# A change to a kernel

A Trainium2 kernel in raw Bass. Each change is traced through the code before it is run; then its result is given, and at the end why.

## The inputs

From the reference program:

~~~python
D_MODEL = 1024
BATCH = 1
SEQ = 1024
DEPTH = 1
CHUNK = 64
LEFT_CHUNKS = 8
BAND = LEFT_CHUNKS + 1
CONV_WIDTH = D_MODEL // 2
CONV_GROUP = 64
CONV_GROUPS = CONV_WIDTH // CONV_GROUP
CONV_K = 3
HEAD_DIM = 64
N_HEADS = (D_MODEL - CONV_WIDTH) // HEAD_DIM
ATTN_WIDTH = N_HEADS * HEAD_DIM
MIX_WIDTH = CONV_WIDTH + ATTN_WIDTH
IN_COLS = 3 * CONV_WIDTH + 3 * ATTN_WIDTH
REL_CLIP = 128
REL_TABLE = (CHUNK - 1) + REL_CLIP + 1
D_FF = 4 * D_MODEL
EPS = 1e-6
NEG_INF = -1e30
kernel_name = "hybrid_conv_chunkattn_block"
_drawn_inputs = setup_inputs
def setup_inputs(seed: int = 0) -> dict:
    key = jax.random.key(seed)
    ks = jax.random.split(key, 16)
    f32 = jnp.float32
    nrm = lambda k, shp, sc: jax.random.normal(k, shp, f32) * sc
    gain = lambda k, shp: 1.0 + 0.01 * jax.random.normal(k, shp, f32)
    return {
        "x": jax.random.normal(ks[0], (BATCH, SEQ, D_MODEL), f32),
        "norm_mix_g": gain(ks[1], (DEPTH, D_MODEL)),
        "w_in": nrm(ks[2], (DEPTH, D_MODEL, IN_COLS), D_MODEL ** -0.5),
        "conv_w": nrm(ks[3], (DEPTH, CONV_K, CONV_WIDTH), CONV_K ** -0.5),
        "conv_b": nrm(ks[4], (DEPTH, CONV_WIDTH), 0.01),
        "q_norm_g": gain(ks[5], (DEPTH, HEAD_DIM)),
        "k_norm_g": gain(ks[6], (DEPTH, HEAD_DIM)),
        "rel_bias": nrm(ks[7], (DEPTH, N_HEADS, REL_TABLE), 0.1),
        "conv_out_g": gain(ks[8], (DEPTH, CONV_WIDTH)),
        "attn_out_g": gain(ks[9], (DEPTH, ATTN_WIDTH)),
        "w_out": nrm(ks[10], (DEPTH, MIX_WIDTH, D_MODEL), MIX_WIDTH ** -0.5),
        "norm_mlp_g": gain(ks[11], (DEPTH, D_MODEL)),
        "w_mlp_in": nrm(ks[12], (DEPTH, D_MODEL, D_FF), D_MODEL ** -0.5),
        "w_mlp_out": nrm(ks[13], (DEPTH, D_FF, D_MODEL), D_FF ** -0.5),
    }
def setup_inputs(seed=0):
    import zlib
    import numpy as np
    out = dict(_drawn_inputs(seed))
    spreads = {}
    factors = {'norm_mix_g': 3.826,
     'conv_b': 64.0,
     'q_norm_g': 8.0,
     'k_norm_g': 8.0,
     'conv_out_g': 58.037,
     'attn_out_g': 56.689,
     'norm_mlp_g': 36.648,
     'rel_bias': 5.814}
    for name, (base, spread) in spreads.items():
        noise = np.random.default_rng([zlib.crc32(name.encode()), seed]).standard_normal(out[name].shape)
        drawn = base * np.exp(spread * noise) if base else spread * noise
        out[name] = __import__('jax').numpy.asarray(drawn.astype(out[name].dtype))
    for name, factor in factors.items():
        out[name] = (out[name] * factor).astype(out[name].dtype)
    return out
~~~

## The kernel

This version passes the check below. Parts that the changes do not touch are left out, as marked.

~~~python
import concourse.bass as bass
from concourse import mybir
from contextlib import ExitStack
F32 = mybir.dt.float32
F32R = mybir.dt.float32r
ALU = mybir.AluOpType
ACT = mybir.ActivationFunctionType
AX = mybir.AxisListType
P = 128
SEQ = 1024
DM = 1024
FF = 4 * DM
CHUNK = 64
LEFT = 8
CW = DM // 2
HD = 64
NHEAD = CW // HD
# ... lines 18 to 21 left out
NT = SEQ // P
KD = DM // P
HALF = 512
NH2 = SEQ // HALF
NPAIR = CW // P
PAIR = P // HD
MAXB = LEFT * CHUNK // P + 1
BANDW = MAXB * P
# ... lines 30 to 36 left out
W1_AT = {np_: n for n, np_ in enumerate(W1_ORDER)}
# ... lines 38 to 46 left out
HI, LO = 0, 1
# ... lines 48 to 51 left out
def build(nc, x, norm_mix_g, w_in, conv_w, conv_b, q_norm_g, k_norm_g, rel_bias,
          conv_out_g, attn_out_g, w_out, norm_mlp_g, w_mlp_in, w_mlp_out, out):
    ctx = ExitStack()
    with ctx:
        BASE = 16512
        KB = 1024
        RA, RB, RC, RD, RE = (BASE + KB * o for o in (0, 64, 96, 128, 192))
        def plan(at):
            cur = [at]
            def put(name, shape, dt):
                size = 4
                for n in shape[1:]:
                    size *= n
                t = nc.alloc_sbuf_tensor_at(name, list(shape), dt, offset=cur[0])
                cur[0] += (size + 31) // 32 * 32
                return t
            return put, cur
# ... lines 69 to 74 stand in the diff
        h11 = put("h11", [P, 2, HALF], F32)
        h12 = put("h12", [P, HALF], F32)
        h21 = put("h21", [P, HALF], F32)
        h22 = put("h22", [P, HALF], F32)
        hs = put("hs", [P, 4, HALF], F32)
        b11 = put("b11", [P, 4, HALF], F32)
        assert top[0] <= RC
        h = nc.alloc_sbuf_tensor_at("h", [P, NT, DM], F32, offset=RC)
        put, top = plan(RC)
        w1a = put("w1a", [P, 4, 2, 4, P], F32R)
        w1r1 = put("w1r1", [P, KD, 2 * P], F32)
        wsum = put("wsum", [P, 4, 4, P], F32)
        assert top[0] <= RD
        put, top = plan(RC)
        b22 = put("b22", [P, 4, HALF], F32)
        t2 = put("t2", [P, 4, HALF], F32)
        b21 = put("b21", [P, 4, HALF], F32)
# ... lines 92 to 94 left out
        qT = put("qT", [P, 2, SEQ], F32R)
        zs = put("zs", [P, 3, HALF], F32)
# ... lines 97 to 99 left out
        on = put("on", [P, 2, HALF], F32)
        osq = put("osq", [P, HALF], F32)
        assert top[0] <= RD
        wo = nc.alloc_sbuf_tensor_at("wo", [P, KD, 2, DM], F32R, offset=RD)
        xt = nc.alloc_sbuf_tensor_at("xt", [P, 4, 2, 4, HALF], F32R, offset=RD)
        acc = nc.alloc_sbuf_tensor_at("acc", [P, 7, 4, HALF], F32, offset=RD)
        w1h = nc.alloc_sbuf_tensor_at("w1h", [P, 2, KD, SEQ], F32R, offset=RA)
        p1s1 = nc.alloc_sbuf_tensor_at("p1s1", [P, HALF], F32, offset=RA + 40 * KB)
        ring = nc.alloc_sbuf_tensor_at("ring", [P, 2, KD, SEQ], F32R, offset=RA)
        put, top = plan(RD)
        wsl = put("wsl", [P, NSLOT, 2, KD, P], F32R)
        WO_EARLY = NSLOT
        kT = put("kT", [P, 2, SEQ], F32R)
        V = put("V", [P, NT, PAIR, 2, HD], F32R)
# ... lines 114 to 120 left out
        woraw = nc.alloc_sbuf_tensor_at("woraw", [P, 2 * KD, SEQ], F32, offset=RA)
        junk = nc.alloc_sbuf_tensor_at("junk", [P, DM], F32, offset=RD + 52 * KB)
        rb = nc.alloc_sbuf_tensor_at("rb", [NHEAD, NTAB], F32, offset=RD + 57 * KB)
        rev = nc.alloc_sbuf_tensor_at("rev", [NHEAD, REVW], F32, offset=RD + 58 * KB)
        put, top = plan(RE)
        w1r0 = nc.alloc_sbuf_tensor_at("w1r0", [P, KD, 2 * P], F32, offset=RE)
        hraw = nc.alloc_sbuf_tensor_at("hraw", [P, HRING, 2, HALF], F32, offset=RE)
        raw = put("raw", [P, 2, KD * P], F32)
        gB = put("gB", [P, DM], F32)
        ident = put("ident", [P, P], F32)
        ones = put("ones", [P, P], F32R)
        prm_all = put("prm_all", [P, 6, NPAIR], F32)
        prm = put("prm", [P, 6], F32)
        gqk = put("gqk", [P, 2], F32)
        eps = put("eps", [P, 1], F32)
        ssx = put("ssx", [P, NT], F32)
        sdx = put("sdx", [P, NT], F32)
        rsx = put("rsx", [P, NT], F32)
        negm = put("negm", [P, UNITS], F32)
        esum = put("esum", [P, UNITS], F32)
        orl = put("orl", [P, 8], F32)
        oss = put("oss", [P, 8], F32)
        osd = put("osd", [P, 8], F32)
        ors = put("ors", [P, 8], F32)
        vT = put("vT", [P, HALF], F32)
# ... lines 146 to 151 stand in the diff
        W0, W1_, W2_, CB, CG, AG = range(6)
        PJ = ctx.enter_context(nc.psum_tensor("PJ", [P, 2, HALF], F32))
        SC = ctx.enter_context(nc.psum_tensor("SC", [P, 2 * HALF], F32))
        PT = ctx.enter_context(nc.psum_tensor("PT", [P, 2 * HALF], F32))
        OS = ctx.enter_context(nc.psum_tensor("OS", [P, 2 * HALF], F32))
        OB, SS = OS[:, 0:HALF], OS[:, HALF:2 * HALF]
        UP, UQ = OB[:, 0:2 * P].rearrange("p (b c) -> p b c", b=2), OB[:, 2 * P:4 * P]
        PJF = PJ[:, :, :].rearrange("p a c -> p (a c)")
        revd = nc.dram_tensor("revd", [NHEAD, REVW], F32, kind="Internal").ap()
        skewd = nc.dram_tensor("skewd", [NHEAD, P, SKEW], F32, kind="Internal").ap()
        hsave = nc.dram_tensor("hsave", [SEQ, DM], F32, kind="Internal").ap().rearrange("(t p) d -> p t d", p=P)
# ... lines 163 to 169 stand in the diff
        u_done t1_done t2_done t3_done y_done
        sm_done ptlo_done rl_done osc_done osq_done oss_done ors_done on_done
        zs_done sq_done sqh_done hi_done vcopy_done cs_done vhi_done exp_done pthi_done ss_read osd_done
        wohi_done wo_ready woq_ready ymhi_done ym_ready mix_done hadd_done wlast_done
        h_outA h_outB h_outC tt_done st_done w1hi_done w1lo_done q1_done
        p1s_done r11_done u2_done u4_done c12_done c21_done c22_done
        rl11_done rl12_done rl21_done rl22_done h11_done h12_done h21_done h22_done hs_done
        b11_in b12_in b21_in b22_in hh2_done wh2_done hl2_done wl2_done ts_done d2_done dr_done
        acc_in acc_zero fin_done
        """.split()
        s = {n: ctx.enter_context(nc.semaphore(n)) for n in names}
        PRIMED = 3
        def wait_alone(eng, sem, value):
            eng.wait_ge(sem, value)
            eng.sem_inc(s["passed"], 1)
        x_in = [ctx.enter_context(nc.semaphore(f"x_in{i}")) for i in range(NT)]
        raw_in = [ctx.enter_context(nc.semaphore(f"raw_in{i}")) for i in range(2)]
        wor_in = [ctx.enter_context(nc.semaphore(f"wor_in{i}")) for i in range(KD)]
# ... lines 188 to 198 left out
        N_B = NPAIR * NW
# ... lines 200 to 202 left out
        FIRST, SECOND = slice(HALF, SEQ), slice(0, HALF)
        def moving(name, hl, k):
            if name == "P1":
                return actT[:, hl, k, FIRST]
            if name == "P2":
                return actT[:, hl, 4 + k, FIRST]
            if name == "P3":
                return actT[:, hl, 4 + k, SECOND]
            return xt[:, {"P5": 0, "P6": 1, "P7": 2, "P4": 3}[name], hl, k, :]
        def w1_slot(name, hl):
            if name in ("P5", "P3", "P4"):
                a, k = {"P5": (0, 0), "P3": (0, 2), "P4": (1, 0)}[name]
                return w1h[:, a, k + hl, SECOND].rearrange("p (k c) -> p k c", c=P)
            return w1a[:, {"P1": 0, "P2": 1, "P6": 2, "P7": 3}[name], hl]
# ... lines 217 to 224 left out
        BANKS = [(OB, PJ[:, 0], PJ[:, 1]), (SS, SC[:, 0:HALF], SC[:, HALF:SEQ])]
# ... lines 226 to 230 left out
        HIDD = {k: i for i, k in enumerate(("h11", "h21", "h22", "s1", "s2", "s3", "s4"))}
        W2_SRC = {"P1": b11, "P6": t2, "P2": b21, "P5": b11, "P7": b12, "P3": b22, "P4": b21}
        TS_FOR = {"P6": (0, 2), "P5": None, "P7": (4, 5), "P4": (6, 7)}
        SETS = [(PT[:, :], OS[:, :]), (PJF, SC[:, :])]
# ... lines 235 to 238 left out
        def unit_bank(n):
            return (PT, SC)[n % 2]
        def unit_out(n, hl):
            kind, t = UNITS_T[n]
            if kind == "x":
                return actT[:, hl, :, col(t)]
            if kind == "b":
                return actT[:, hl, 4:8, col(t)]
            a = 0 if kind == "u" else 2
            return xt[:, a:a + 2, hl, :, (t - 4) * P:(t - 3) * P]
# ... lines 249 to 260 left out
        def _(sp):
# ... lines 262 to 270 left out
            for i, g in enumerate((q_norm_g, k_norm_g)):
                for r in range(PAIR):
                    sp.dma_start(gqk[r * HD:(r + 1) * HD, i:i + 1], g.rearrange("o d -> d o"),
# ... lines 274 to 278 left out
            sp.wait_ge(s["rev_built"], 3)
            sp.dma_start(revd, rev[:, :]).then_inc(s["rev_out"], 16)
            with sp.Fori(1, NPAIR) as nxt:
                for w in range(2, NW + 2):
                    sp.wait_ge(s["w_ready"], nxt * NW + (w - 1 - NW))
                    load_in(nxt, w % NW, -1 if w < NW else 0)
            for w in range(2, NW):
                sp.wait_ge(s["w_ready"], (NPAIR - 1) * NW + w - 1)
                load_in(NPAIR - 1, w)
            sp.wait_ge(s["proj_done"], PRIMED + (NPAIR - 1) * G + 9)
            for k in range(KD):
# ... lines 290 to 293 left out
            sp.wait_ge(s["w_ready"], N_B)
            load_w1(0)
            for t in range(NT):
                if t == 0:
                    sp.wait_ge(s["sc_done"], NPAIR * UNITS)
                if t == 2:
                    sp.wait_ge(s["qklo_done"], NPAIR * 3)
# ... lines 301 to 316 left out
            def load_w2(tile, b, f, a, sem):
                sp.dma_start(tile[:, :, :], w2_t[b, f, :, :, half(a)]).then_inc(s[sem], 16)
# ... lines 319 to 331 left out
            def load_acc(j):
                sp.dma_start(acc[:, j], hsave[:, 4 * (j // 2):4 * (j // 2) + 4, half(j % 2)]).then_inc(s["acc_in"], 16)
# ... lines 334 to 339 left out
            sp.wait_ge(s["tr_done"], NT + len(UNITS_T))
# ... lines 341 to 377 left out
                                                    (b22, 1, 1, 11, 0, "b22_in"), (b21, 1, 0, 13, 0, "b21_in")):
                    if at == duo_ and b + 1 < NBLK:
                        sp.wait_ge(s["wl2_done"], 14 * b + duo_ + 1)
                        load_w2(tile, b + 1, f, a, sem)
            sp.wait_ge(s["dr_done"], 2 * (NPROD2 - 4))
            sp.dma_start(out_t[:, 0:4, half(0)], acc[:, 0]).then_inc(s["out_written"], 16)
            sp.wait_ge(s["fin_done"], 5)
            sp.dma_start(out_t[:, 4:8, half(1)], acc[:, 3]).then_inc(s["out_written"], 16)
            sp.wait_ge(s["dr_done"], 2 * (NPROD2 - 1))
            sp.dma_start(out_t[:, 0:4, half(1)], acc[:, 1]).then_inc(s["out_written"], 16)
            for p in range(4):
                sp.wait_ge(s["dr_done"], 2 * (NPROD2 - 1) + p + 1)
                sp.dma_start(out_t[:, 4 + p, half(0)], acc[:, 2, p]).then_inc(s["out_written"], 16)
            sp.wait_ge(s["out_written"], 16 * 7)
        @block.gpsimd
        def _(pool):
            nc.gpsimd.memset(ident[:, :], 0.0).then_inc(s["consts"], 1)
# ... lines 395 to 401 stand in the diff
                    wait_alone(pool, s["proj_done"], it * G + (PRIMED + (w + 1 if w >= NSLOT else w - 2)))
                    nc.gpsimd.tensor_copy(wsl[:, sl, HI], raw_k[:, w % 2]).then_inc(s["whi_done"], 1)
                    pool.wait_ge(s["whi_done"], it * NW + (w + 1))
                    nc.gpsimd.tensor_tensor(wsl[:, sl, LO], raw_k[:, w % 2], wsl[:, sl, HI].bitcast(F32),
                                            ALU.subtract).then_inc(s["w_ready"], 1)
                    if w == 2:
                        pool.wait_ge(s["sqh_done"], it * 6 + 2)
# ... lines 409 to 416 stand in the diff
                                        wo[:, k, HI, :].rearrange("p (a c) -> p a c", a=2).bitcast(F32), ALU.subtract
                                        ).then_inc(s["woq_ready"], 1)
            def w1_sum(i, j):
                r = w1_raw(i)
                a11, a12, a21, a22 = r[:, 0:4, 0:P], r[:, 4:8, 0:P], r[:, 0:4, P:2 * P], r[:, 4:8, P:2 * P]
                x0, x1, op = ((a21, a22, ALU.add), (wsum[:, 0], a11, ALU.subtract), (a11, a21, ALU.subtract),
                              (a12, wsum[:, 1], ALU.subtract))[j]
                if j == 0:
                    pool.wait_ge(w1_in[i % 2], 16 * (i // 2 + 1))
                if j in (1, 3):
                    pool.wait_ge(s["st_done"], 4 * i + (1 if j == 1 else 2))
                if i:
                    pool.wait_ge(s["w1lo_done"], W1_AT[(("P5", "P6", "P7", "P3")[j], i - 1)] + 1)
                    if j == 1:
                        pool.wait_ge(s["st_done"], 4 * i)
                nc.gpsimd.tensor_tensor(wsum[:, j], x0, x1, op).then_inc(s["st_done"], 1)
            def w1_lo(n):
                name, i = W1_ORDER[n]
                pool.wait_ge(s["w1hi_done"], n + 1)
                nc.gpsimd.tensor_tensor(w1_slot(name, LO), w1_operand(name, i), w1_slot(name, HI).bitcast(F32), ALU.subtract
                                        ).then_inc(s["w1lo_done"], 1)
            for n, (name, i) in enumerate(W1_ORDER):
# ... lines 439 to 449 left out
            def w2_sum(b, j, d):
                c = slice(2 * d, 2 * d + 2)
                if j == 0:
                    pool.wait_ge(s["b12_in"], 16 * (b + 1))
                    nc.gpsimd.tensor_tensor(b11[:, c], b12[:, c], b11[:, c], ALU.subtract).then_inc(s["ts_done"], 1)
                if j == 1:
# ... lines 456 to 459 left out
                    nc.gpsimd.tensor_tensor(t2[:, c], b22[:, c], b11[:, c], ALU.subtract).then_inc(s["ts_done"], 1)
                if j == 2:
                    nc.gpsimd.tensor_tensor(b12[:, c], b22[:, c], b12[:, c], ALU.subtract).then_inc(s["ts_done"], 1)
                if j == 3:
                    nc.gpsimd.tensor_tensor(b21[:, c], b21[:, c], t2[:, c], ALU.subtract).then_inc(s["ts_done"], 1)
            for n in range(NDUO):
# ... lines 466 to 474 left out
                nc.gpsimd.tensor_tensor(duo(n)[1][LO], W2_SRC[name][:, 2 * d:2 * d + 2], duo(n)[1][HI].bitcast(F32),
                                        ALU.subtract).then_inc(s["wl2_done"], 1)
# ... lines 477 to 483 left out
        REST = (G - NLEAD) * 3 * KD
# ... lines 485 to 493 left out
        def _(act):
            act.sem_inc(s["ss_read"], 2)
            act.dma_start(rb[:, :], rel_bias[0]).then_inc(s["rel_in"], 16)
            act.wait_ge(s["masks_ok"], 3)
            act.activation(osd[:, 0:1], eps[:, 0:1], ACT.Sqrt).then_inc(s["act_warm"], 1)
            def x_stats(t):
                act.wait_ge(x_in[t], 16)
                if t:
                    act.wait_ge(s["ssx_done"], t)
                act.activation(junk[:, :], xin[:, t, :], ACT.Square, accum_out=ssx[:, t:t + 1]).then_inc(s["ssx_done"], 1)
                act.wait_ge(s["ssx_done"], t + 1)
                act.activation(sdx[:, t:t + 1], ssx[:, t:t + 1], ACT.Sqrt, bias=eps[:, 0:1],
                               scale=1.0 / DM).then_inc(s["sdx_done"], 1)
            def x_hi(t):
                act.wait_ge(s["tr_done"], t + 1)
                act.activation(actT[:, HI, :, t * P:(t + 1) * P],
                               (SC, PT)[t % 2][:, :].rearrange("p (k c) -> p k c", c=P), ACT.Copy).then_inc(s["xhi_done"], 1)
            for t in range(NT):
                x_stats(t)
                if t >= 2:
                    x_hi(t - 2)
            def squares(it, n, src):
                act.activation(sq[:, zbuf(n)], src, ACT.Square).then_inc(s["sq_done"], 1)
# ... lines 517 to 523 stand in the diff
                act.wait_ge(s["proj_done"], it * G + (PRIMED + g + 1))
                act.activation(zs[:, n % 2], PJ[:, g % 2], ACT.Copy).then_inc(s["zs_done"], 1)
                squares(it, n, PJ[:, g % 2])
            def deviation(it, n):
                act.wait_ge(s["ones_done"], it * 6 + (n + 1))
# ... lines 529 to 535 stand in the diff
                act.activation(vT[:, :], PJ[:, g % 2], ACT.Copy).then_inc(s["vcopy_done"], 1)
            def v_hi(it, n):
                act.wait_ge(s["vt_done"], it * 2 + (n + 1))
                act.activation(V[:, 4 * n:4 * n + 4, :, HI],
                               PT[:, HALF:SEQ].rearrange("p (t a d) -> p t a d", t=4, a=PAIR), ACT.Copy
                               ).then_inc(s["vhi_done"], 1)
            def c_copy(it, n):
                g = 6 + 3 * n
                act.wait_ge(s["proj_done"], it * G + (PRIMED + g + 1))
                if n:
                    act.wait_ge(s["u_done"], it * 2 + 1)
                act.activation(cs[:, :], PJ[:, g % 2], ACT.Copy).then_inc(s["cs_done"], 1)
            def exps(it, u):
                L = P * keys(u)
                act.wait_ge(s["sm_done"], it * UNITS + (u + 1))
                act.activation(prob[:, u % 2, 0:L], prob[:, u % 2, 0:L], ACT.Exp, bias=negm[:, u:u + 1], scale=-1.0,
                               accum_out=esum[:, u:u + 1]).then_inc(s["exp_done"], 1)
            def pt_hi(it, u):
                L = P * keys(u)
                act.wait_ge(s["pt_done"], it * UNITS + (u + 1))
                act.activation(pT[:, HI, 0:L], PT[:, 0:L], ACT.Copy).then_inc(s["pthi_done"], 1)
            def o_dev(it, g):
                act.wait_ge(s["oss_done"], it * 2 + (g + 1))
                act.activation(osd[:, :], oss[:, :], ACT.Sqrt, bias=eps[:, 0:1], scale=1.0 / HD).then_inc(s["osd_done"], 1)
            def o_store(it, g):
                act.wait_ge(s["ot_done"], it * 2 + (g + 1))
                act.activation(ymix[:, 4 * g:4 * g + 4, bass.ds(it + NPAIR, 1), :].rearrange("p t o c -> p t (o c)"),
                               SS[:, :].rearrange("p (t c) -> p t c", c=P), ACT.Copy,
                               scale=prm[:, AG:AG + 1]).then_inc(s["ss_read"], 1)
            def bias_load(it):
                for lo, hi, c0 in ((0, HD, 0), (HD, P, CHUNK)):
                    c1 = BANDW - CHUNK if lo == 0 else BANDW
                    act.dma_start(bias[lo:hi, :, c0:VARY],
                                  bass.AP(revd.tensor, it * (PAIR * REVW), [[0, hi - lo], [REVW, PAIR], [1, VARY - c0]])
                                  ).then_inc(s["bias_in"], 16)
                    act.dma_start(bias[lo:hi, :, VARY:c1],
                                  bass.AP(skewd.tensor, it * (PAIR * P * SKEW) + (lo * (SKEW - 1) + P - 1),
                                          [[SKEW - 1, hi - lo], [P * SKEW, PAIR], [1, c1 - VARY]])
                                  ).then_inc(s["bias_in"], 16)
            def ym_hi(t):
                act.activation(actT[:, HI, :, col(t)], ymix[:, t], ACT.Copy).then_inc(s["ymhi_done"], 1)
            def wo_hi(k):
                act.wait_ge(wor_in[k], 16)
                act.activation(wo[:, k, HI, :].rearrange("p (a c) -> p a c", a=2), woraw[:, 2 * k:2 * k + 2, 0:HALF], ACT.Copy
                               ).then_inc(s["wohi_done"], 1)
            def iteration(it, last):
                exps(it, 0)
                for u in range(UNITS):
# ... lines 584 to 601 left out
                    if u == 9:
                        act.wait_ge(s["y_done"], it * 2 + 1)
                        squares(it, 4, zs[:, 2])
# ... lines 605 to 610 left out
                    if u in (11, 12) and last:
                        act.wait_ge(s["proj_done"], PRIMED + (NPAIR - 1) * G + u - 1)
                        wo_hi(u - 11)
                    if u == 13 and last:
                        act.wait_ge(s["proj_done"], PRIMED + NPAIR * G)
# ... lines 616 to 618 left out
                    if u == 13:
                        act.wait_ge(s["y_done"], it * 2 + 2)
                        squares(it, 5, zs[:, 2])
# ... lines 622 to 638 left out
                else:
                    deviation(it, 5)
                    act.wait_ge(s["pv_done"], NPAIR * UNITS)
# ... lines 642 to 644 left out
                    for k in range(5, KD):
                        wo_hi(k)
                    o_store(it, 1)
                    act.wait_ge(s["znc_done"], 2 * NPAIR)
                    act.activation(osd[:, 0:1], eps[:, 0:1], ACT.Copy).then_inc(s["mix_done"], 1)
# ... lines 650 to 665 left out
            with act.Fori(0, NPAIR - 1) as it:
                iteration(it, False)
            iteration(NPAIR - 1, True)
            def unit_hi(n):
                act.wait_ge(s["tr_done"], NT + n + 1)
                if UNITS_T[n] == ("u", 4):
                    act.wait_ge(s["wlast_done"], 1)
                act.activation(unit_out(n, HI), unit_in(n), ACT.Copy).then_inc(s["xhi_done"], 1)
            def w1_hi(n):
# ... lines 675 to 686 left out
                act.activation(w1_slot(name, HI), w1_operand(name, i), ACT.Copy).then_inc(s["w1hi_done"], 1)
            def p1_copy(i):
# ... lines 689 to 691 left out
                act.activation(p1s(i), BANKS[i % 2][0], ACT.Copy).then_inc(s["p1s_done"], 1)
# ... lines 693 to 718 left out
            def sq11(i):
                act.wait_ge(s["q1_done"], W1_AT[("P2", i)] + 1)
                if i == 0:
                    act.wait_ge(s["tr_done"], NT + len(UNITS_T))
# ... lines 723 to 734 left out
            def duo_hi(n):
# ... lines 736 to 743 left out
                act.activation(duo(n)[0][HI], hraw[:, n % HRING], ACT.Copy).then_inc(s["hh2_done"], 1)
# ... lines 745 to 748 left out
                act.activation(duo(n)[1][HI], W2_SRC[name][:, 2 * d:2 * d + 2], ACT.Copy).then_inc(s["wh2_done"], 1)
# ... lines 750 to 755 left out
                    if name == "P2":
                        sq11(i)
                name, i = W1_ORDER[g - 1]
                if g < NQ:
                    act.wait_ge(s["q1_done"], g + 1)
                if name in ("P5", "P3", "P4") and g >= 4:
                    sq_other({"P5": "c22", "P3": "c12", "P4": "c21"}[name], i)
                if 7 <= g + 5 < NQ:
                    w1_hi(g + 5)
                if g in (NQ - 6, NQ - 4):
                    duo_hi((g - (NQ - 6)) // 2)
            for n in range(2, NDUO):
                duo_hi(n)
        @block.vector
        def _(dve):
            vec = nc.vector
            vec.memset(eps[:, :], EPS).then_inc(s["masks_ok"], 1)
# ... lines 773 to 778 stand in the diff
            flat = BANDW - CLIP
            dve.wait_ge(s["rel_in"], 16)
            vec.tensor_copy(rev[:, 0:flat], rb[:, NTAB - 1:NTAB].broadcast_to([NHEAD, flat])).then_inc(s["rev_built"], 1)
            vec.tensor_copy(rev[:, flat:flat + NTAB - 1], rb[:, NTAB - 2::-1]).then_inc(s["rev_built"], 1)
            vec.tensor_copy(rev[:, flat + NTAB - 1:REVW],
                            rb[:, 0:1].broadcast_to([NHEAD, REVW - flat - NTAB + 1])).then_inc(s["rev_built"], 1)
            def x_scale(t):
                dve.wait_ge(s["sdx_done"], t + 1)
                vec.reciprocal(rsx[:, t:t + 1], sdx[:, t:t + 1]).then_inc(s["rsx_done"], 1)
                dve.wait_ge(s["rsx_done"], t + 1)
                vec.scalar_tensor_tensor(xin[:, t, :], xin[:, t, :], rsx[:, t:t + 1], gB[:, :],
                                         ALU.mult, ALU.mult).then_inc(s["xs_done"], 1)
            def lo_part(t, cols, banks=(SC, PT)):
                vec.tensor_tensor(actT[:, LO, :, cols], banks[t % 2][:, :].rearrange("p (k c) -> p k c", c=P),
                                  actT[:, HI, :, cols].bitcast(F32), ALU.subtract).then_inc(s["xlo_done"], 1)
            dve.wait_ge(s["g_in"], 16)
            for t in range(NT):
                x_scale(t)
                if t >= 2:
                    dve.wait_ge(s["xhi_done"], t - 1)
                    lo_part(t - 2, slice((t - 2) * P, (t - 1) * P))
            def squares_lo(it, n):
                dve.wait_ge(s["sqh_done"], it * 6 + (n + 1))
                vec.tensor_tensor(sql[:, n % 2], sq[:, zbuf(n)], sqh[:, n % 2].bitcast(F32), ALU.subtract
                                  ).then_inc(s["sql_done"], 1)
            def inverse(it, n, part=None, extra=0):
                b = zbuf(n)
                c = slice(0, HALF) if part is None else slice(part * (HALF // 2), (part + 1) * (HALF // 2))
                if part != 1:
                    dve.wait_ge(s["ss_read"], it * 8 + (TURN[n] + 3 + extra))
                op = vec.reciprocal(sq[:, b, c], sq[:, b, c])
                if part != 0:
                    op.then_inc(s["rs_done" if n < 4 else "rsc_done"], 1)
            def qk_scale(it, n):
                dve.wait_ge(s["rs_done"], it * 4 + (n + 1))
# ... lines 814 to 823 stand in the diff
                dve.wait_ge(s["cs_done"], it * 2 + (n + 1))
                dve.wait_ge(s["halo_done"], it * 2 + (n + 1))
                vec.tensor_tensor(ub[:, 2:HALF + 2], PJ[:, g % 2], cs[:, :], ALU.mult).then_inc(s["u_done"], 1)
            def conv_tap(it, n, i):
                z = zs[:, 2]
                if i == 0:
                    if n:
                        dve.wait_ge(s["znc_done"], it * 2 + 1)
                    dve.wait_ge(s["u_done"], it * 2 + (n + 1))
                    dve.wait_ge(s["prm_ready"], it + 1)
                    vec.tensor_scalar(z, ub[:, 2:HALF + 2], prm[:, W2_:W2_ + 1], prm[:, CB:CB + 1], ALU.mult, ALU.add
                                      ).then_inc(s["t1_done"], 1)
                if i == 1:
                    dve.wait_ge(s["t1_done"], it * 2 + (n + 1))
                    vec.scalar_tensor_tensor(z, ub[:, 1:HALF + 1], prm[:, W1_:W1_ + 1], z, ALU.mult, ALU.add
                                             ).then_inc(s["t2_done"], 1)
                if i == 2:
# ... lines 841 to 846 left out
            def conv_out(it, n):
                g = 8 + 3 * n
                dve.wait_ge(s["proj_done"], it * G + (PRIMED + g + 1))
                vec.tensor_tensor(zs[:, 2], PJ[:, g % 2], zs[:, 2], ALU.mult).then_inc(s["y_done"], 1)
            def conv_scale(it, n):
                dve.wait_ge(s["rsc_done"], it * 2 + (n + 1))
                vec.scalar_tensor_tensor(ymix[:, 4 * n:4 * n + 4, bass.ds(it, 1), :].rearrange("p t o c -> p t (o c)"),
                                         zs[:, 2].rearrange("p (t c) -> p t c", c=P), prm[:, CG:CG + 1],
                                         sq[:, 2].rearrange("p (t c) -> p t c", c=P), ALU.mult, ALU.mult
                                         ).then_inc(s["znc_done"], 1)
            def v_lo(it, n):
                dve.wait_ge(s["vhi_done"], it * 2 + (n + 1))
                t = slice(4 * n, 4 * n + 4)
                vec.tensor_tensor(V[:, t, :, LO], PT[:, HALF:SEQ].rearrange("p (t a d) -> p t a d", t=4, a=PAIR),
                                  V[:, t, :, HI].bitcast(F32), ALU.subtract).then_inc(s["vlo_done"], 1)
            def scores(it, u):
                L = P * keys(u)
                wait_alone(dve, s["sc_done"], it * UNITS + (u + 1))
                c0 = score_at(u)
                vec.tensor_tensor_reduce(out=prob[:, u % 2, 0:L], in0=SC[:, c0:c0 + L], in1=bias[:, u % 2, BANDW - L:BANDW],
                                         scale=-1.0, scalar=3.0e38, op0=ALU.add, op1=ALU.min,
                                         accum_out=negm[:, u:u + 1]).then_inc(s["sm_done"], 1)
            def pt_lo(it, u):
                L = P * keys(u)
                dve.wait_ge(s["pthi_done"], it * UNITS + (u + 1))
                vec.tensor_tensor(pT[:, LO, 0:L], PT[:, 0:L], pT[:, HI, 0:L].bitcast(F32), ALU.subtract
# ... lines 873 to 879 left out
            og = on[:, :, :].rearrange("p g (u d) -> p g u d", d=HD)
# ... lines 881 to 884 left out
            def per_unit(a):
                return a[:, :].rearrange("p (u o) -> p u o", o=1).broadcast_to([P, 8, HD])
            def o_scale(it, g):
# ... lines 888 to 895 left out
                vec.tensor_reduce(oss[:, :], osq[:, :].rearrange("p (u d) -> p u d", d=HD), AX.X, ALU.add
# ... lines 897 to 902 left out
            def ym_lo(t):
                dve.wait_ge(s["ymhi_done"], t + 1)
                vec.tensor_tensor(actT[:, LO, :, col(t)], ymix[:, t], actT[:, HI, :, col(t)].bitcast(F32), ALU.subtract
                                  ).then_inc(s["ym_ready"], 1)
            def wo_lo(k):
                dve.wait_ge(s["wohi_done"], k + 1)
                vec.tensor_tensor(wo[:, k, LO, :].rearrange("p (a c) -> p a c", a=2), woraw[:, 2 * k:2 * k + 2, 0:HALF],
                                  wo[:, k, HI, :].rearrange("p (a c) -> p a c", a=2).bitcast(F32), ALU.subtract
# ... lines 911 to 1015 left out
            dve.wait_ge(s["masks_ok"], 3)
            squares_lo(0, 0)
            for t in (NT - 2, NT - 1):
                dve.wait_ge(s["xhi_done"], t + 1)
                lo_part(t, slice(t * P, (t + 1) * P))
            dve.wait_ge(s["prm_in"], 16 * 10)
            vec.tensor_scalar(gqk[:, 0:1], gqk[:, 0:1], HD ** -0.5, None, ALU.mult).then_inc(s["prm_g"], 1)
            dve.wait_ge(s["prm_g"], 1)
# ... lines 1024 to 1030 left out
            with dve.Fori(0, NPAIR - 1) as it:
                iteration(it, False)
            iteration(NPAIR - 1, True)
            def unit_lo(n):
                dve.wait_ge(s["xhi_done"], NT + n + 1)
                vec.tensor_tensor(unit_out(n, LO), unit_in(n), unit_out(n, HI).bitcast(F32), ALU.subtract
# ... lines 1037 to 1040 left out
            def t13(q):
                (xa, xb), (ya, yb) = parts(q), parts(4 + q)
                dve.wait_ge(s["xs_done"], NT + 5 + q)
                dve.wait_ge(s["tr_done"], NT + q + 1)
                vec.tensor_tensor(xa, ya, xa, ALU.subtract).then_inc(s["tt_done"], 1)
                dve.wait_ge(s["tt_done"], 4 * q + 1)
                vec.tensor_tensor(ya, yb, ya, ALU.subtract).then_inc(s["tt_done"], 1)
            def t24(q):
                (xa, xb), (ya, yb) = parts(q), parts(4 + q)
                dve.wait_ge(s["tr_done"], NT + UNITS_T.index(("b", 4 + q)) + 1)
                dve.wait_ge(s["tt_done"], 4 * q + 2)
                vec.tensor_tensor(yb, yb, xa, ALU.subtract).then_inc(s["tt_done"], 1)
                dve.wait_ge(s["tt_done"], 4 * q + 3)
                vec.tensor_tensor(xb, xb, yb, ALU.subtract).then_inc(s["tt_done"], 1)
            for t in range(NT):
                dve.wait_ge(xr_in[t], 16)
                for a in range(2):
                    if t == NT - 1 and a == 1:
                        dve.wait_ge(s["wlast_done"], 1)
                    else:
                        dve.wait_ge(s["proj_done"], PRIMED + G * NPAIR + 2 * t + a + 1)
                    vec.tensor_tensor(h[:, t, half(a)], SC[:, half(a)] if t == 1 else PJ[:, a], h[:, t, half(a)], ALU.add).then_inc(s["hadd_done"], 1)
# ... lines 1063 to 1102 left out
            def hid_sums(i):
# ... lines 1104 to 1106 left out
                for j, (x0, x1, op) in enumerate(((h12[:, :], h22[:, :], ALU.add), (hs[:, 0], h11[:, i % 2], ALU.subtract),
                                                  (h11[:, i % 2], h12[:, :], ALU.subtract))):
# ... lines 1109 to 1113 left out
            def hid_sum4(i):
# ... lines 1115 to 1118 left out
                vec.tensor_tensor(hs[:, 3], h21[:, :], hs[:, 1], ALU.subtract).then_inc(s["hs_done"], 1)
            def duo_lo(n):
                dve.wait_ge(s["hh2_done"], n + 1)
                vec.tensor_tensor(duo(n)[0][LO], hraw[:, n % HRING], duo(n)[0][HI].bitcast(F32), ALU.subtract
                                  ).then_inc(s["hl2_done"], 1)
            def drain(q):
# ... lines 1125 to 1128 left out
                for a in range(2):
                    src = SETS[q % 2][a].rearrange("p (i c) -> p i c", c=HALF)
                    dst = acc[:, j, 2 * a:2 * a + 2]
                    if a == 0:
                        dve.wait_ge(s["d2_done"], 2 * q + 2)
                    if q < 7 and j >= 4:
                        vec.tensor_copy(dst, src).then_inc(s["dr_done"], 1)
                    else:
                        vec.tensor_tensor(dst, src, dst, ALU.add).then_inc(s["dr_done"], 1)
# ... lines 1138 to 1170 left out
            for p in range(4):
                src = SETS[q % 2][p // 2][:, half(p % 2)]
# ... lines 1173 to 1175 left out
        def _(pe):
            mm = nc.tensor.matmul
            pe.sem_inc(s["proj_done"], PRIMED)
            pe.wait_ge(s["consts"], 2)
            def x_transpose(t):
# ... lines 1181 to 1183 left out
                bank = (SC, PT)[t % 2]
                for k in range(KD):
                    last = nc.tensor.transpose(bank[:, k * P:(k + 1) * P], xin[:, t, k * P:(k + 1) * P], ident[:, :])
                last.then_inc(s["tr_done"], 1)
            def group_product(it, g, r, first=False, cols=slice(0, HALF)):
                kind, hf = GROUPS[g]
                w, k, (a, b) = ORDER.index(kind), r // 3, PASSES[r % 3]
                if r == 0:
                    if hf == 0:
                        pe.wait_ge(s["w_ready"], it * NW + (w + 1))
                    if g in (0, 1):
                        if not first:
# ... lines 1196 to 1199 left out
                                           8: ("cs_done", 2, 1), 9: ("u_done", 2, 1), 10: ("y_done", 2, 1),
                                           11: ("cs_done", 2, 2)}[g]
                        pe.wait_ge(s[sem], it * per + count)
                c = slice(hf * HALF + cols.start, hf * HALF + cols.stop)
                last = mm(PJ[:, g % 2, cols], wsl[:, w % NSLOT, a, k], actT[:, b, k, c],
                          start=(r == 0), stop=(r == 3 * KD - 1))
                if r == 3 * KD - 1 and cols.stop == HALF:
                    last.then_inc(s["proj_done"], 1)
            def sum_squares(it, n, extra=0):
                if n == 1:
                    pe.wait_ge(s["sqlk_done"], it + 1)
                else:
                    pe.wait_ge(s["sql_done"], it * 5 + (0, None, 1, 2, 3, 4)[n] + 1)
                pe.wait_ge(s["ss_read"], it * 8 + (TURN[n] + 2 + extra))
                mm(SS[:, :], ones[:, :], sqh[:, n % 2], start=True, stop=False)
                mm(SS[:, :], ones[:, :], sql[:, n % 2], start=False, stop=True).then_inc(s["ones_done"], 1)
# ... lines 1216 to 1224 stand in the diff
                    pe.wait_ge(s["sm_done"], it * UNITS + u)
                at = score_at(u)
                k0 = (t - nb + 1) * P - at
# ... lines 1228 to 1234 stand in the diff
                pe.wait_ge(s["exp_done"], it * UNITS + (u + 1))
                if u == 8:
                    pe.wait_ge(s["vlo_done"], it * 2 + 2)
                if u:
                    pe.wait_ge(s["ptlo_done"], it * UNITS + u)
                for j in range(keys(u)):
                    last = nc.tensor.transpose(PT[:, j * P:(j + 1) * P], prob[:, u % 2, j * P:(j + 1) * P], ident[:, :])
                last.then_inc(s["pt_done"], 1)
            def prob_v(it, u):
                t, hh = u // 2, u % 2
                nb = keys(u)
                pe.wait_ge(s["ptlo_done"], it * UNITS + (u + 1))
                if u == 0:
                    pe.wait_ge(s["vlo_done"], it * 2 + 1)
                if u % 2 == 0 and u:
                    pe.wait_ge(s["oq_done"], it * (UNITS // 2) + u // 2)
                for j in range(nb):
                    last = mm(UP,
                              V[:, t - nb + 1 + j, hh].rearrange("p a d -> p (a d)"), pT[:, :, j * P:(j + 1) * P],
# ... lines 1254 to 1264 left out
            def w_out_products(t, hf, k):
                for n, (a, b) in enumerate(PASSES):
                    last = mm(SC[:, half(hf)] if t == 1 else PJ[:, hf], actT[:, a, k, col(t)], wo[:, k, b, half(hf)],
                              start=(k == 0 and n == 0), stop=(k == KD - 1 and n == 2))
                if k == KD - 1:
# ... lines 1270 to 1284 left out
            def iteration(it, last):
                n = 0
                def fill(count):
                    nonlocal n
                    for m in range(n, n + count):
                        g = NLEAD + m // (3 * KD)
                        group_product(it + g // G, g % G, m % (3 * KD))
# ... lines 1292 to 1328 left out
                if not last:
                    rest = REST + 4 * 3 * KD - n
# ... lines 1331 to 1341 left out
                else:
# ... lines 1343 to 1348 left out
                    for k in range(2, KD):
# ... lines 1350 to 1355 left out
            for r in range(3 * KD):
                if r == 12:
                    x_transpose(4)
                group_product(0, 0, r, first=True, cols=slice(0, HALF // 2))
            pe.wait_ge(s["xlo_done"], 4)
            for r in range(3 * KD):
                if r == 8:
                    x_transpose(5)
                group_product(0, 0, r, first=True, cols=slice(HALF // 2, HALF))
            pe.wait_ge(s["mask_set"], 3)
            for g in (1,):
                for r in range(3 * KD):
# ... lines 1368 to 1371 left out
                    group_product(0, g, r, first=True)
            for r in range(3 * KD):
# ... lines 1374 to 1377 left out
            for r in range(3 * KD):
# ... lines 1379 to 1381 left out
            with pe.Fori(0, NPAIR - 1) as it:
                iteration(it, False)
            iteration(NPAIR - 1, True)
            def unit_transpose(n):
# ... lines 1386 to 1389 left out
                if kind == "x" or kind == "b":
                    pe.wait_ge(s["xs_done"], NT + t + 1)
                    src = [ymix[:, t, k, :] for k in range(0 if kind == "x" else 4, KD)]
                else:
                    pe.wait_ge(s["tt_done"], 4 * (t - 4) + 4)
                    first, second = ((t - 4, 0), (t, 4)) if kind == "u" else ((t, 0), (t - 4, 4))
                    src = [ymix[:, a, c + k, :] for a, c in (first, second) for k in range(4)]
                for j, x_ in enumerate(src):
                    last = nc.tensor.transpose(bank[:, j * P:(j + 1) * P], x_, ident[:, :])
                last.then_inc(s["tr_done"], 1)
            def product(n):
# ... lines 1401 to 1403 left out
                if name == "P1":
                    if i == 0:
                        pe.wait_ge(s["xlo_done"], NT + 4)
                        pe.wait_ge(s["oq_done"], NPAIR * UNITS // 2)
                    elif i == 1:
                        pe.wait_ge(s["ss_read"], NPAIR * 8 + 2)
# ... lines 1410 to 1423 left out
                for r in range(12):
                    k, (a, b) = r // 3, PASSES[r % 3]
                    last = mm(out_, w1_slot(name, a)[:, k], moving(name, b, k), start=(r == 0 and name in ("P1", "P6", "P7")),
                              stop=(r == 11), skip_group_check=True)
                last.then_inc(s["q1_done"], 1)
            for t in range(2, NT):
                pe.wait_ge(s["ym_ready"], t + 1)
                for hf in range(2):
                    pe.wait_ge(s["hadd_done"], 2 * t - 1 + hf if t > 2 else 1 + hf)
                    for k in range(KD):
# ... lines 1434 to 1439 left out
            def duo_products(n, tiles=range(4)):
# ... lines 1441 to 1453 left out
                for p in tiles:
                    out_ = SETS[q % 2][p // 2][:, half(p % 2)]
                    for r in range(6):
                        j, (a, b) = r // 3, PASSES[r % 3]
                        last = mm(out_, hid_[a][:, j, p * P:(p + 1) * P], w_[b][:, j, :],
# ... lines 1459 to 1491 left out
~~~

## The check

Each version is built for the chip and then run in the instruction-level simulator with its race detector on. The run must end, and the outputs must be finite and agree with the reference within bounds. A version can fail by a data race, a semaphore race, a deadlock, NaN or inf, wrong values, a read of memory that it has not written, or a refusal by the build. The simulator fills memory that was never written with NaN and refuses most reads of bytes that still belong to an earlier tile. The race detector takes semaphore waits and drains, with what follows from them, as order. Queue order serves between TensorE's matmuls and transposes, except in the row-tile case below; on another engine it does not order a compute instruction's write after an earlier compute instruction's read, whatever the distance. It also counts as data races, when nothing orders them, two engines on one PSUM bank and 32-partition quadrant, reads included; two matmuls from different row tiles of one tiling mode into one bank and quadrant; and two Pool instructions in which different Q7 cores both read or both write the same 16 partitions, the cores being counted from each operand's start partition. A wait on an engine's compute instruction covers its earlier compute instructions. Most reads of SBUF or PSUM bytes last written under another tensor's name are refused, padding included.

## Change 1, to the kernel above

~~~diff
--- before.py
+++ after.py
@@ -69,6 +69,8 @@
         actT = nc.alloc_sbuf_tensor_at("actT", [P, 2, KD, SEQ], F32R, offset=RA)
         xin = nc.alloc_sbuf_tensor_at("xin", [P, NT, DM], F32, offset=RB)
         ymix = nc.alloc_sbuf_tensor_at("ymix", [P, NT, KD, P], F32, offset=RB)
+        qz = nc.alloc_sbuf_tensor_at("qz", [P, NT, KD, P], F32R, offset=RB)
+        QZ = (NPAIR - 1, 2 * NPAIR - 1)
         put, top = plan(RB)
         u2 = put("u2", [P, 2, HALF], F32)
         u4 = put("u4", [P, HALF], F32)
@@ -146,6 +148,11 @@
         assert top[0] <= nc.sbuf_usable_end, (top[0], nc.sbuf_usable_end)
         def half(n):
             return slice(n * HALF, (n + 1) * HALF)
+        HEADS = (slice(0, HD), slice(HD, P))
+        def q_plane(hh, hl, n, rows):
+            if hh == 0:
+                return qT[rows, hl, half(n)].rearrange("p (t c) -> p t c", c=P)
+            return qz[rows, 4 * n:4 * n + 4, QZ[hl], :]
         def col(t):
             c = (t + NT // 2) % NT * P
             return slice(c, c + P)
@@ -163,7 +170,7 @@
         hidd = nc.dram_tensor("hidd", [7, NF, P, HALF], F32, kind="Internal").ap()
         names = """
         g_in prm_in rel_in rev_out skew_out bias_in g_again out_written
-        consts act_warm passed mask_set masks_ok prm_g rev_built
+        consts qt_zero qz_zero act_warm passed mask_set masks_ok prm_g rev_built
         ssx_done sdx_done rsx_done xs_done tr_done xhi_done xlo_done
         whi_done w_ready proj_done ones_done vt_done sc_done pt_done pv_done us_done uq_done oq_done ot_done
         prm_ready halo_done sql_done sqlk_done qlo_done rs_done zn_done rsc_done znc_done qklo_done vlo_done
@@ -395,7 +402,7 @@
             pool.wait_ge(s["consts"], 1)
             nc.gpsimd.affine_select(out=ident[:, :], in_=ident[:, :], compare_op=ALU.not_equal, fill=1.0, base=0,
                                     pattern=[[-1, P]], channel_multiplier=1).then_inc(s["consts"], 1)
-            with pool.Fori(0, NPAIR) as it:
+            def weights(it, first):
                 for w in range(NW):
                     sl = w % NSLOT
                     pool.wait_ge(raw_in[w % 2], it * (NW // 2 * 16) + 16 * (w // 2 + 1))
@@ -409,8 +416,24 @@
                         nc.gpsimd.tensor_tensor(sql[:, 1], sq[:, 1], sqh[:, 1].bitcast(F32), ALU.subtract
                                                 ).then_inc(s["sqlk_done"], 1)
                         pool.wait_ge(s["hi_done"], it * 4 + 1)
-                        nc.gpsimd.tensor_tensor(qT[:, LO, half(0)], zs[:, 0], qT[:, HI, half(0)].bitcast(F32),
-                                                ALU.subtract).then_inc(s["qlo_done"], 1)
+                        pool.wait_ge(s["sqlk_done"], it + 1)
+                        for hh, rows in enumerate(HEADS):
+                            if hh:
+                                pool.wait_ge(s["qlo_done"], it * 2 + 1)
+                            nc.gpsimd.tensor_tensor(q_plane(hh, LO, 0, rows),
+                                                    zs[rows, 0].rearrange("p (t c) -> p t c", c=P),
+                                                    q_plane(hh, HI, 0, rows).bitcast(F32), ALU.subtract
+                                                    ).then_inc(s["qlo_done"], 1)
+                        pool.wait_ge(s["qlo_done"], it * 2 + 2)
+                    if w == 1 and first:
+                        pool.wait_ge(s["tr_done"], NT)
+                        pool.wait_ge(s["w_ready"], 2)
+                        for slot in QZ:
+                            nc.gpsimd.memset(qz[HEADS[0], :, slot, :].bitcast(F32), 0.0).then_inc(s["qz_zero"], 1)
+                        pool.wait_ge(s["qz_zero"], len(QZ))
+            weights(0, True)
+            with pool.Fori(1, NPAIR) as it:
+                weights(it, False)
             for k in POOL_WO:
                 pool.wait_ge(s["wohi_done"], k + 1)
                 nc.gpsimd.tensor_tensor(wo[:, k, LO, :].rearrange("p (a c) -> p a c", a=2), woraw[:, 2 * k:2 * k + 2, 0:HALF],
@@ -517,7 +540,7 @@
                 act.activation(sqh[:, n % 2], src, ACT.Square).then_inc(s["sqh_done"], 1)
             def take(it, n):
                 if n == 2:
-                    act.wait_ge(s["qlo_done"], it + 1)
+                    act.wait_ge(s["qlo_done"], it * 2 + 2)
                 if n == 3:
                     act.wait_ge(s["qklo_done"], it * 3 + 1)
                 g = QKGROUP[n]
@@ -529,7 +552,12 @@
                 act.activation(sq[:, zbuf(n)], SS[:, :], ACT.Sqrt, bias=eps[:, 0:1], scale=1.0 / HD).then_inc(s["ss_read"], 1)
             def qk_hi(it, n):
                 act.wait_ge(s["zn_done"], it * 4 + (n + 1))
-                act.activation((qT, kT)[n % 2][:, HI, half(n // 2)], zs[:, n % 2], ACT.Copy).then_inc(s["hi_done"], 1)
+                if n % 2 == 0:
+                    for hh, rows in enumerate(HEADS):
+                        op = act.activation(q_plane(hh, HI, n // 2, rows), zs[rows, 0].rearrange("p (t c) -> p t c", c=P), ACT.Copy)
+                else:
+                    op = act.activation(kT[:, HI, half(n // 2)], zs[:, 1], ACT.Copy)
+                op.then_inc(s["hi_done"], 1)
             def v_copy(it, n):
                 g = 2 + 3 * n
                 act.wait_ge(s["proj_done"], it * G + (PRIMED + g + 1))
@@ -773,6 +801,7 @@
             vec.memset(bias[0:HD, :, BANDW - CHUNK:BANDW], NEG).then_inc(s["masks_ok"], 1)
             vec.memset(bias[HD:P, :, 0:CHUNK], NEG).then_inc(s["masks_ok"], 1)
             vec.memset(ones[:, :].bitcast(F32), 0.0).then_inc(s["mask_set"], 1)
+            vec.memset(qT[HEADS[1], :, :].bitcast(F32), 0.0).then_inc(s["qt_zero"], 1)
             dve.wait_ge(s["mask_set"], 1)
             vec.memset(ones[0:HD, 0:HD].bitcast(F32), 1.0).then_inc(s["mask_set"], 1)
             vec.memset(ones[HD:P, HD:P].bitcast(F32), 1.0).then_inc(s["mask_set"], 1)
@@ -814,10 +843,14 @@
                 vec.scalar_tensor_tensor(zs[:, n % 2], zs[:, n % 2], gqk[:, n % 2:n % 2 + 1], sq[:, n % 2],
                                          ALU.mult, ALU.mult).then_inc(s["zn_done"], 1)
             def qk_lo(it, n):
-                dst = (qT, kT)[n % 2]
                 dve.wait_ge(s["hi_done"], it * 4 + (n + 1))
-                vec.tensor_tensor(dst[:, LO, half(n // 2)], zs[:, n % 2], dst[:, HI, half(n // 2)].bitcast(F32),
-                                  ALU.subtract).then_inc(s["qklo_done"], 1)
+                if n % 2 == 0:
+                    for hh, rows in enumerate(HEADS):
+                        op = vec.tensor_tensor(q_plane(hh, LO, n // 2, rows), zs[rows, 0].rearrange("p (t c) -> p t c", c=P),
+                                               q_plane(hh, HI, n // 2, rows).bitcast(F32), ALU.subtract)
+                else:
+                    op = vec.tensor_tensor(kT[:, LO, half(n // 2)], zs[:, 1], kT[:, HI, half(n // 2)].bitcast(F32), ALU.subtract)
+                op.then_inc(s["qklo_done"], 1)
             def conv_gate(it, n):
                 g = 7 + 3 * n
                 dve.wait_ge(s["proj_done"], it * G + (PRIMED + g + 1))
@@ -1216,9 +1249,12 @@
             def score(it, u):
                 t, hh = u // 2, u % 2
                 nb = keys(u)
-                hp = slice(hh * HD, (hh + 1) * HD)
+                if u < 2:
+                    pe.wait_ge(s["qlo_done"], it * 2 + (u + 1))
                 if u == 0:
-                    pe.wait_ge(s["qlo_done"], it + 1)
+                    pe.wait_ge(s["qt_zero"], 1)
+                if u == 1:
+                    pe.wait_ge(s["qz_zero"], len(QZ))
                 if u in (0, 8):
                     pe.wait_ge(s["qklo_done"], it * 3 + (1 if u == 0 else 3))
                 if u:
@@ -1228,7 +1264,7 @@
                 for c0, c1 in ((at, min(HALF, at + nb * P)), (HALF, at + nb * P)):
                     if c0 < c1:
                         for n, (a, b) in enumerate(PASSES):
-                            last = mm(SC[:, c0:c1], qT[hp, a, t * P:(t + 1) * P], kT[hp, b, k0 + c0:k0 + c1],
+                            last = mm(SC[:, c0:c1], q_plane(hh, a, t // 4, slice(0, P))[:, t % 4], kT[:, b, k0 + c0:k0 + c1],
                                       start=(n == 0), stop=(n == 2))
                 last.then_inc(s["sc_done"], 1)
             def prob_transpose(it, u):
~~~

### Trace

1. Hunks in order.
 - Allocation: `qz` [P, NT, KD, P] F32R at RB, on the bytes of `xin` and `ymix`; QZ = (3, 7).
 - `HEADS`, `q_plane`: head 0 uses `qT`, head 1 uses `qz[rows, 4n:4n+4, 3 or 7, :]`.
 - Semaphores `qt_zero`, `qz_zero`.
 - Pool: `weights(0, True)` then Fori(1, NPAIR); q lo split in two ops with `qlo_done` 2 per pair; two `qz` memsets after w=1 of the first pair.
 - ACT: `take(…,2)` waits `it*2+2`; `qk_hi` splits q.
 - DVE: memset of `qT[64:128]`; `qk_lo` splits q.
 - PE: `score` contracts over 128 partitions, with new waits.

2. Shapes and legality. `qT[rows, hl, half(n)]` becomes [64, 4, 128]; `zs[rows, 0]` becomes the same; the `qz` slice is [64, 4, 128]. In the matmul, `q_plane(...)[:, t % 4]` is [128, 128] and `kT[:, b, ...]` has 128 partitions, at most 512 columns by the `HALF` split. Starts are partitions 0 or 64. Each DVE subtract has both inputs on the same start partition, so the VectorE different-quadrant hazard in the Trainium skill (VectorE: DVE Perf Modes) does not arise. The Pool ops touch SBUF only. `qz` takes 8*8*128*4 = 32768 bytes, exactly RB to RC. Legal.

3. Arithmetic. For head 0, rows 64 to 127 of `qT` must be zero in both HI and LO. `vec.memset(qT[HEADS[1], :, :]...)` covers both planes, and every later q write to `qT` uses rows 0:64. For head 1, rows 0:64 of `qz` slots 3 and 7 are zeroed for all 8 tiles; q writes go to rows 64:128. The foreign head's finite k rows meet zeros, so each sum equals the former 64-row product. Could the unused half be NaN on the k side? `kT` is written on all partitions by `qk_hi` and `qk_lo`, and `qklo_done` is waited for at u=0 (1) and u=8 (3). Finite.

4. Does the zeroing of `qz` hit live `xin`? Pool waits `tr_done` NT = 8. PE reads of `xin` are then over; the DVE scaling precedes `xs_done`, and ACT's `x_stats` precedes `sdx_done`, on which that scaling waits. For the ACT writes to `qz` rows 64:128, `x_hi(7)` itself needs `tr_done` 8. DVE runs `lo_part` for 6 and 7, needing `xhi_done` 8, before the loop code that scales q and raises `zn_done`. The x bytes are dead by then.

5. Can the `tr_done` 8 wait deadlock? Pool stands there having raised `w_ready` to 2. Group 0 (q, half 0) needs `w_ready` 1 and group 1 (k, half 0) needs 2. Group 2 (v) needs 3, raised only after the memsets. Transposes 4 and 5 are printed inside group 0's two halves. Transposes 6 and 7 are in left-out lines. The body of group 1 has four such lines before its product, the size of two `if` blocks with one transpose each. If one stood inside group 2 after its r=0 wait, a deadlock would follow; no printed line shows that. Transposes 6 and 7 depend on `xs_done` and freed SC/PT banks; DVE's t=6 and t=7 trips and ACT's `x_hi(4)`, `x_hi(5)` supply those with no Pool input. The cycle remains possible only through unseen placement.

6. Pool core ownership. Per the Trainium skill (GPSIMD Engine Reference), consecutive Pool instructions do not order the cores; the check counts cores from the start partition. The op on rows 64:128 thus uses cores 0 to 3 on partitions normally served by 4 to 7. Before it, `pool.wait_ge(s["sqlk_done"], it + 1)` covers every full-width op, and `qlo_done` `it*2+1` covers the head-0 op. After it, `qlo_done` `it*2+2` is awaited before w=3. At it=0 the values are 1 and 2; at it=3, 7 and 8. The memsets start at partition 0, follow `w_ready` 2 and are themselves awaited. Ordered on both sides.

7. Counts. `hi_done` still rises once per n: the head-1 ACT op carries it and a wait on it covers the earlier op. `qklo_done` stays 3 per pair. `take(it,2)` overwrites `zs[:,0]` after `it*2+2`, when both Pool reads are done. Scores u=0 and u=1 wait `it*2+1` and `it*2+2`; Pool had waited `hi_done`, so HI is covered too. u=1 also waits `qz_zero` 2. Units 8 and 9 read tile 4, covered by `qklo_done` 3, which follows both DVE ops of n=2. In the peeled call w=0 waits `proj_done` 1 against the primed 3; at it=1, w=0 waits 13, the old value.

8. Does `ymix` traffic destroy `qz`? Pairs 0, 1 and 2 write slots 0,4 / 1,5 / 2,6, never 3 or 7, so the zero rows persist. Pair 3 writes slots 3 and 7 while scoring. `conv_scale(3, 0)` writes tiles 0 to 3 of slot 3, last read by u=7. Its input goes through `squares(it, 4, ...)` at ACT's u=9, behind `exps` for units past 7, hence behind `sm_done` and `sc_done`; DVE's own `scores` waits point the same way. `conv_scale(3, 1)` needs tiles 4 to 7 dead after u=15: `deviation(it, 5)` stands in the branch after the last unit loop, and `inverse` waits on its `ss_read`.

9. `o_store(3, 0)` writes tiles 0 to 3 of slot 7 after `ot_done`, which requires the PV results of units 0 to 7, each past its own score. `o_store(3, 1)` similarly follows all 16. These PE results also follow the `qz_zero` and `qlo_done` waits, so the overwrites are ordered with Pool's writes. The printed pair-3 writes cover slots 3 and 7 on all partitions under the name `ymix` before `ym_hi` reads whole tiles; slots 0 to 2 and 4 to 6 were never written as `qz` at all.

10. Rewrites between pairs. Does `qk_hi(it+1, 0)` race with head-1 scores of pair it? The old code read tiles 0 to 3 of `qT` rows 64:128 at the same odd units, up to u=7; the location moved but reader, writer and token interval did not. For the next pair's halves the dependency chain through the projection schedule is partly in left-out lines. The new cross-row reads touch only constant zeros in q, and in `kT` the other 64 rows: head 0 now reads rows 64:128, but head 1 (u=15) still comes later than u=14, so the last full `kT` reader is unchanged. DVE's `qT` memset is ordered before PE by `qt_zero`.

11. Weighing. No certain fault was found. The riskiest new access is `qz` beneath `ymix` in the last pair, closed by `deviation(it, 5)` after the unit loop and by `ot_done`. The remaining danger is the unseen position of transposes 6 and 7 against Pool's `tr_done` wait, a deadlock if misplaced. The forecast is that the version passes.

Verdict before the run: it passes the check (chance of passing: 83 in 100).

### Result

The version passed the check. It also gave the right result on a Trainium2 chip.

## Why change 1 passed

A near version failed with a data race:

~~~text
RaceCondition: Serialization hazard (Pool instruction with Q7 core 4 writing SBUF partitions 64-79 then Pool instruction with Q7 core 0 writing SBUF partitions 64-79): the earlier instruction is Pool instruction #7 and engine Pool is only synchronized with Pool instructions through #5 when the current instruction issues; two Q7 cores both reading, or both writing, the same 16 SBUF partitions at the same time can corrupt data and hang the Pool engine (seen on trn2 hardware). Make the Pool engine wait for the earlier instruction's completion before it issues the current one.
Earlier instruction:
[cut]
~~~

From that version to this one:

~~~diff
--- before.py
+++ after.py
@@ -403,5 +403,4 @@
             nc.gpsimd.affine_select(out=ident[:, :], in_=ident[:, :], compare_op=ALU.not_equal, fill=1.0, base=0,
                                     pattern=[[-1, P]], channel_multiplier=1).then_inc(s["consts"], 1)
-            nc.gpsimd.memset(qT[HEADS[1], :, :].bitcast(F32), 0.0).then_inc(s["qt_zero"], 1)
             def weights(it, first):
                 for w in range(NW):
@@ -418,13 +417,19 @@
                                                 ).then_inc(s["sqlk_done"], 1)
                         pool.wait_ge(s["hi_done"], it * 4 + 1)
+                        pool.wait_ge(s["sqlk_done"], it + 1)
                         for hh, rows in enumerate(HEADS):
+                            if hh:
+                                pool.wait_ge(s["qlo_done"], it * 2 + 1)
                             nc.gpsimd.tensor_tensor(q_plane(hh, LO, 0, rows),
                                                     zs[rows, 0].rearrange("p (t c) -> p t c", c=P),
                                                     q_plane(hh, HI, 0, rows).bitcast(F32), ALU.subtract
                                                     ).then_inc(s["qlo_done"], 1)
+                        pool.wait_ge(s["qlo_done"], it * 2 + 2)
                     if w == 1 and first:
                         pool.wait_ge(s["tr_done"], NT)
+                        pool.wait_ge(s["w_ready"], 2)
                         for slot in QZ:
                             nc.gpsimd.memset(qz[HEADS[0], :, slot, :].bitcast(F32), 0.0).then_inc(s["qz_zero"], 1)
+                        pool.wait_ge(s["qz_zero"], len(QZ))
             weights(0, True)
             with pool.Fori(1, NPAIR) as it:
@@ -797,4 +802,5 @@
             vec.memset(bias[HD:P, :, 0:CHUNK], NEG).then_inc(s["masks_ok"], 1)
             vec.memset(ones[:, :].bitcast(F32), 0.0).then_inc(s["mask_set"], 1)
+            vec.memset(qT[HEADS[1], :, :].bitcast(F32), 0.0).then_inc(s["qt_zero"], 1)
             dve.wait_ge(s["mask_set"], 1)
             vec.memset(ones[0:HD, 0:HD].bitcast(F32), 1.0).then_inc(s["mask_set"], 1)
~~~

The place easiest to break is Pool work starting at partition 64. In `q_plane(hh, LO, 0, rows)` with `HEADS[1]`, core 0 writes partitions 64-79, which core 4 serves in every full-width Pool operation. Pool issue order does not separate the cores.

Two orders protect this. `pool.wait_ge(s["sqlk_done"], it + 1)`, then `pool.wait_ge(s["qlo_done"], it * 2 + 1)`, finishes the earlier operations before the head-1 subtract. `pool.wait_ge(s["qlo_done"], it * 2 + 2)` finishes that subtract before the next full-width copy. The zeroing of `qT[HEADS[1], :, :]` runs on `vec`, where no Q7 core takes part.

The near version had that memset on Pool right after the full-width `affine_select`, and lacked these waits around the subtracts. Its message reports core 4 writing partitions 64-79, then core 0 writing them, with Pool synchronized through #5 while the earlier instruction is #7. The pair is not named. Likely it is `affine_select` and the `qT` memset, the first such pair in program order; the full-width `sql[:, 1]` subtract before the head-1 subtract has the same orientation. The rule comes from the message; the code supplies the start partitions. The deciding overlap is of partitions, not bytes.

The trace in hindsight. The forecast was right. Step 6 decided it: it counted cores from partition 64 and found waits on both sides of the head-1 subtract. The near version's failure confirms the rule that it counted by; it does not show that each of those waits is needed. Step 10 placed the `qT` memset on DVE, ordered by `qt_zero`. Recounted: 32768 bytes for `qz`, `qlo_done` 1 and 2 in pair 0 and 7 and 8 in pair 3, `proj_done` 1 and then 13 at w=0. Step 5 rested on the left-out place of transposes 6 and 7, and step 10 partly on left-out projection scheduling. The pass shows no deadlock at `tr_done` 8 and no reported race between pairs.

To carry over. When a Pool instruction is split by partition or made to start at partition 64, count its Q7 cores from that start and look for a completion wait between it and each full-width Pool neighbour, before and after, even where the bytes differ.
